# A change to a kernel

A Trainium2 kernel in raw Bass. Each change is traced through the code before it is run; then its result is given, and at the end why.

## The inputs

From the reference program:

~~~python
D_MODEL = 1024
BATCH = 1
SEQ = 256
DEPTH = 1
MLA_HEADS = 4
QK_NOPE = 128
QK_ROPE = 64
V_HEAD = 128
Q_LORA = 256
KV_LORA = 256
QK_HEAD = QK_NOPE + QK_ROPE
MLA_WIDTH = MLA_HEADS * V_HEAD
HG_HEADS = 4
HG_DK = 128
HG_DV = 128
HG_FDIM = HG_HEADS * HG_DK
HG_WIDTH = HG_HEADS * HG_DV
CHUNK = 64
D_MIX = MLA_WIDTH + HG_WIDTH
D_FF = -(-8 * D_MODEL // (3 * 256)) * 256
PLE_DIM = 256
ROPE_THETA = 10000.0
EPS = 1e-6
Q_BLOCK = 128
IN_SIZES = (Q_LORA, KV_LORA, QK_ROPE, HG_FDIM, HG_FDIM, HG_FDIM, HG_WIDTH, HG_WIDTH)
D_IN = sum(IN_SIZES)
IN_SPLITS = tuple(int(v) for v in np.cumsum(IN_SIZES)[:-1])
HEAD_DIM = 64
MOBA_HEADS = 8
FOX_HEADS = 8
A_WIDTH = MOBA_HEADS * HEAD_DIM
B_WIDTH = FOX_HEADS * HEAD_DIM
ROPE_DIM = HEAD_DIM // 4
ROPE_THETA_2 = 500000.0
MOBA_BLOCK = 256
MOBA_TOPK = 3
MOBA_Q_CHUNK = 64
FORGET_BIAS_CENTER = 3.0
PEER_HEADS = 8
PEER_NKEYS = 128
PEER_NEXPERTS = PEER_NKEYS * PEER_NKEYS
PEER_KEY_DIM = 256
PEER_HALF = PEER_KEY_DIM // 2
def setup_inputs(seed=0):
    out = dict(first_inputs(seed))
    for name, value in second_inputs(seed + 1).items():
        if name != "x":
            out[name + "_2"] = value
    return out
def setup_inputs(seed=0):
    import zlib
    import numpy as np
    out = dict(_drawn_inputs(seed))
    spreads = {}
    factors = {'g_qa': 5.759,
     'g_kva': 4.327,
     'g_qn': 5.474,
     'g_kn': 6.151,
     'lb_param': 5.772,
     'g_ple': 3.817,
     'norm_mix_g_2': 4.812,
     'norm_ffn_g_2': 14.702,
     'norm_final_g_2': 8.003}
    for name, (base, spread) in spreads.items():
        noise = np.random.default_rng([zlib.crc32(name.encode()), seed]).standard_normal(out[name].shape)
        drawn = base * np.exp(spread * noise) if base else spread * noise
        out[name] = __import__('jax').numpy.asarray(drawn.astype(out[name].dtype))
    for name, factor in factors.items():
        out[name] = (out[name] * factor).astype(out[name].dtype)
    return out
~~~

## The kernel

This version passes the check below. Parts that the changes do not touch are left out, as marked.

~~~python
from contextlib import ExitStack
import numpy as np
import concourse.bass as bass
from concourse import mybir
DT = mybir.dt
F = DT.float32
FR = DT.float32r
U32 = DT.uint32
ALU = mybir.AluOpType
ACT = mybir.ActivationFunctionType
AX = mybir.AxisListType.X
EPS = 1e-6
RAW, SPL = 4, 4
LOOK = 3
LAST = 4
FFT = 22
NE = 128
NP, NB = 47, 5
ORDER = list(range(NE - NP, NE)) + list(range(NE - NP - 1, -1, -1))
# ... lines 20 to 55 left out
        self.sem, self.n = sem, 0
    def up(self, instruction):
        instruction.then_inc(self.sem, 1)
        self.n += 1
        return self.n
# ... lines 61 to 65 left out
def two(a, n):
    return slice(a * n, a * n + a)
def program(nc, I, out):
    with ExitStack() as ctx:
        sems = {}
        def S(name):
            if name not in sems:
                sems[name] = ctx.enter_context(nc.semaphore("s_" + name))
            return sems[name]
        units = plan()
        index = {u: n for n, u in enumerate(units)}
        def nth(*unit):
            return index[unit]
# ... lines 79 to 93 left out
        st = sb("st", [128, 64])
# ... lines 95 to 103 left out
        B = [ctx.enter_context(nc.psum_tensor(f"bank{i}", [128, 512], F)) for i in range(8)]
# ... lines 105 to 251 left out
        h6 = sb("h6", [128, 2, 1024], F, GT0)
        sq6 = sb("sq6", [128, 2, 1024], F, GT0 + 8192)
        M = Area(R0, GT0 + 1024 * (NE - NP))
# ... lines 255 to 259 left out
        eq = sb("eq", [128, 2, 8, 16, 16], F, QH)
        SS = M.p
        ss = M("ss", [128, 2, 16, 128])
        s2 = M("s2", [128, 4, 128])
        sv = M("sv", [128, 2, 16, 16])
        si = M("si", [128, 2, 16, 16], U32)
        sif = M("sif", [128, 2, 16, 16])
        cand = M("cand", [128, 8, 112])
        bst = M("bst", [128, 2, 8, 16])
        pos_ = M("pos_", [128, 2, 8, 16], U32)
        PA = M.p
        pa = M("pa", [128, 4, 8, 16], U32)
        paf = M("paf", [128, 2, 4, 8, 16])
        ij = M("ij", [128, 2, 2, 8, 16])
        sm5 = M("sm5", [128, 16])
        tq = M("tq", [128, 2, 512])
        qs = [(sb(f"qsh{i}", [128, 1024], FR, a), sb(f"qsl{i}", [128, 1024], FR, b))
              for i, (a, b) in enumerate(((SS, SS + 4096), (SS + 8192, SS + 12288), (QH + 8192, QH + 12288),
                                          (QH + 4096, PA)))]
        Q0 = nth("T", "w_peer_q_2", 0, 512, 0)
        def parts_of(u):
            return qs[u - Q0] if Q0 <= u < Q0 + 4 else (wh[u % SPL], wl[u % SPL])
        def freed_by(u):
            if Q0 <= u < Q0 + 4:
                return Q0 - 8
            return u - (8 if Q0 + 4 <= u < Q0 + 8 else SPL) + 1
        def turned_at(t, i):
            if t == 4:
                return (0, 2, 1, 3)[i], (0, 2, 1, 3)[i]
            return (i if t in (1, 5) else 4 + i), i
        def tile(m):
            return 1 - m // 4, m % 2, m % 4 // 2, 128 * (m % 4 // 2 + 1)
        def parts_until(m):
            return 6 * (m // 4) + (0, 1, 2, 4)[m % 4]
        def built(n):
            return 4 * min(max(0, n - NP - 1), 64)
        def of_expert(n):
# ... lines 297 to 302 stand in the diff
            def fetch(dst, src, name):
                e.dma_start(dst, src).then_inc(S("in_" + name), 16)
            def weights(n):
                for u in range(loaded[0], n):
                    if u >= RAW:
                        e.wait_ge(S("lo"), u - RAW + 1)
                    e.dma_start(raw[u % RAW][:, :], I["wts"][u]).then_inc(S(f"raw{u % RAW}"), 16)
                loaded[0] = n
            loaded = [0]
            xi = I["x"].rearrange("a (q p) d -> p (a q) d", q=2)
            def fetch_x(q):
                for n in range(2):
                    c = two(512, n)
                    fetch(x[:, q, c], xi[:, q, c], f"x{q}{n}")
            fetch(grow[:, :], I["g_mix"], "g0")
            fetch_x(0)
            weights(2)
            fetch_x(1)
            weights(RAW)
            fetch(posi[:, :], I["positions"], "small")
            fetch(ifq[:, :], I["invf"], "small")
            fetch(lb[:, :, :], I["lb"], "small")
            fetch(gqa[:, :], I["g_qkva"], "small")
            fetch(gqk[:, :], I["g_qkn"], "small")
            fetch(gqkr[:, :, :], I["g_qkr"], "small")
            fetch(goutb[:, :], I["g_hgo"], "small")
            weights(nth("D", "w_o", 6))
            e.wait_ge(S("PT_ps"), 4)
            e.wait_ge(S("pv"), 2)
            fetch(gb2[:, :], I["g_ffn"], "ffn")
            fetch(ptok[:, :, :], I["p"].rearrange("a b (q p) d -> p (a b q) d", q=2), "ffn")
            weights(nth("E", "w_gate", 512))
            e.wait_ge(S("done"), nth("D", "w_o", 7) + 1)
            fetch(gpc[:, :], I["g_ple"], "later")
            fetch(gb4[:, :], I["norm_mix_g_2"], "later")
            fetch(wf[:, :, :], I["w_f"], "later")
            fetch(bf[:, :], I["b_forget_2"], "later")
            fetch(cs2[:, :, :, :], I["cs2"], "later")
            weights(nth("D", "w_out_2", 3))
            for w in range(2):
                e.wait_ge(S(f"b_lo{w}"), 2)
            fetch(gb5[:, :], I["norm_ffn_g_2"], "peer")
            fetch(sk[:, :, :], I["sk"], "peer")
            weights(nth("E", "w_peer_q_2", 1024))
            e.wait_ge(S("x"), 16)
            fetch(I["spill"], x[:, :, :], "spill")
            weights(nth("D", "peer_expert_v_2", ORDER[20]))
            e.wait_ge(S("G_ps"), 64)
            e.wait_ge(S("in_spill"), 16)
            fetch(x[:, :, :], I["spill"], "end")
# ... lines 353 to 368 stand in the diff
            def signal(instruction, name):
                ended[name] = ended.get(name, 0) + 1
                prev[0] = name
                instruction.then_inc(S(name), 1)
            def one_by_one():
                if prev[0]:
                    e.wait_ge(S(prev[0]), ended[prev[0]])
            def fill(o, v, name="pool"):
                one_by_one()
                signal(e.memset(o, v), name)
            def keep(o, op, v, pattern, mult, name="pool", base=0):
                one_by_one()
                signal(e.affine_select(out=o, in_=o, compare_op=op, fill=v, base=base, pattern=pattern,
                                       channel_multiplier=mult), name)
            def root(o, ms, made, n, name):
                e.wait_ge(S(made), n)
                one_by_one()
                signal(e.tensor_tensor(o, ms, mhalf[:, 0:o.free_size()], ALU.pow), name)
            def product(o, a, b, name, op=ALU.mult):
                one_by_one()
                signal(e.tensor_tensor(o, a, b, op), name)
            def norm(t):
                for q in range(2):
                    root(st[:, 4 + q:5 + q], st[:, 2 + q:3 + q], "ms", 2 * t + q + 1, "rs")
            fill(mhalf[:, :], -0.5)
            fill(ident[:, :], 0.0)
            keep(ident[:, :], ALU.not_equal, 1.0, [[-1, 128]], 1, "const")
            fill(qTr[:, :, :], 0.0)
            fill(kdz[:, :, :, :, :], 0.0)
            norm(0)
            fill(msk[:, :], 1.0)
            fill(msk[:, 0:1025:64], 0.0, "const")
            fill(MF[:, :, :], 1.0)
            keep(MF[:, 0, :], ALU.is_ge, 0.0, [[1, 128]], -1)
            keep(MF[:, 1, :], ALU.is_ge, 0.0, [[-1, 128]], 1)
            fill(MF[0:64, 0, 64:128], 0.0)
            fill(MF[64:128, 1, 0:64], 0.0, "const")
            fill(qz[:, :, :, :], 0.0, "const")
            root(st[:, 12:16], st[:, 40:44], "ms_1", 1, "rs_1")
# ... lines 408 to 410 left out
            for i in (1, 0):
                root(st[:, 32 + 8 * i:40 + 8 * i], st[:, 48 + 8 * i:56 + 8 * i], "ms_1", 3 - i, "rs_1")
# ... lines 413 to 442 left out
        def vector(e):
# ... lines 444 to 457 left out
            def mean(o, s, squares, n, count, made):
                e.wait_ge(S(squares), n)
                e.tensor_scalar(o, s, 1.0 / count, EPS, ALU.mult, ALU.add).then_inc(S(made), 1)
            def norm_mean(t, q):
                mean(st[:, 2 + q:3 + q], st[:, q:q + 1], "sq", 2 * t + q + 1, 1024, "ms")
            def half_sums(t, q):
                e.wait_ge(S("sq"), 2 * t + q + 1)
                e.tensor_scalar(st[:, 2 + q:3 + q], st[:, q:q + 1], st[:, 6 + q:7 + q], EPS, ALU.add,
                                ALU.add).then_inc(S("ms"), 1)
            def norm_scale(t, q, o, g):
# ... lines 468 to 470 left out
                for n in range(2):
# ... lines 472 to 474 left out
                    e.scalar_tensor_tensor(out=o[:, q, c], in0=x[:, q, c], scalar=st[:, 4 + q:5 + q],
                                           in1=g[:, c] if t else B[2 + n][:, :], op0=ALU.mult,
                                           op1=ALU.mult).then_inc(S("h"), 1)
            def turn_low(t, i):
                q, j = i // 2, i % 2
                o = (slice(None), slice(4 * j, 4 * j + 4), slice(128 * q, 128 * q + 128))
# ... lines 481 to 485 left out
            half_sums(0, 0)
# ... lines 487 to 491 left out
            half_sums(0, 1)
# ... lines 493 to 506 left out
            n = own.up(e.tensor_scalar(an2[:, :, 1, :], ang[:, :, 0, :], 0.15915494309189535, 0.25, ALU.mult, ALU.add))
            for v in (12582912.0, -12582912.0):
                e.wait_ge(own.sem, n)
                n = own.up(e.tensor_scalar(an2[:, :, :, :], an2[:, :, :, :], v, None, ALU.add))
            for c in (6.28125, 0.0019350051879882812, 3.019916050561733e-07):
                e.wait_ge(own.sem, n)
                n = own.up(e.scalar_tensor_tensor(out=ang[:, :, :, :], in0=an2[:, :, :, :], scalar=-c,
                                                  in1=ang[:, :, :, :], op0=ALU.mult, op1=ALU.add))
            e.wait_ge(own.sem, n)
            n = own.up(e.tensor_scalar(ang[:, :, 1, :], ang[:, :, 1, :], 1.5707963267948966, None, ALU.add))
# ... lines 517 to 527 left out
            n = own.up(e.tensor_tensor(lb1[:, :, :], lb[:, 0:2, :], lb[:, 2:4, :], ALU.add))
# ... lines 529 to 533 left out
            n_lb = own.up(e.tensor_scalar(lb2[:, :, :], lb1[:, :, :], -1.0, 1.0, ALU.mult, ALU.add))
# ... lines 535 to 540 left out
            mean(st[:, 40:44], st[:, 6:10], "sq_1", 4, 256, "ms_1")
# ... lines 542 to 544 left out
            for n in (0, 2, 1, 3):
                c = cq[:, n // 2, two(256, n % 2)]
                e.scalar_tensor_tensor(out=c, in0=c, scalar=st[:, 12 + n:13 + n], in1=gqa[:, two(256, n % 2)],
                                       op0=ALU.mult, op1=ALU.mult).then_inc(S("scaled"), 1)
            low(8)
            def gate(n):
# ... lines 551 to 555 left out
                e.tensor_scalar(f, f, lb2[:, d, i:i + 1], lb1[:, d, i:i + 1], ALU.mult, ALU.add).then_inc(S("f"), 1)
                e.wait_ge(S("f"), n + 1)
                e.tensor_scalar(kk[:, d, i, :], f, -1.0, 1.0, ALU.mult, ALU.add).then_inc(S("k"), 1)
# ... lines 559 to 576 left out
            def scan(d):
                b = sg[:, d, :, :].rearrange("p h t -> p (h t)")
                e.wait_ge(S("lf"), d + 1)
                if d == 0:
                    e.wait_ge(S("const"), 2)
                    e.tensor_tensor_scan(b, msk[:, 0:1024], b, 0.0, ALU.mult, ALU.add).then_inc(S("b"), 1)
                else:
                    e.tensor_tensor_scan(b[:, ::-1], msk[:, 1:1025][:, ::-1], b[:, ::-1], 0.0, ALU.mult,
                                         ALU.add).then_inc(S("b"), 1)
# ... lines 586 to 610 left out
            def states(d, i):
# ... lines 612 to 618 left out
                for c in steps:
# ... lines 620 to 624 left out
                    t = e.scalar_tensor_tensor(out=St[:, i, c + step, :], in0=St[:, i, c, :],
                                               scalar=dls[d][:, 4 * i + c:4 * i + c + 1], in1=p,
                                               op0=ALU.mult, op1=ALU.add)
# ... lines 628 to 639 left out
            def turned_by_angle(i, x1, x2, o, a, b, spread, made=None):
                for z, op in enumerate((ALU.subtract, ALU.add)):
# ... lines 642 to 660 left out
            def headed(i):
                s, o = st[:, 16 + 8 * i:24 + 8 * i], st[:, 48 + 8 * i:56 + 8 * i]
                if i:
                    mean(o, s, "sq_1", 12, 192, "ms_1")
                else:
                    e.wait_ge(S("sq_1"), 20)
                    e.tensor_scalar(o, s, 1.0, EPS * 192, ALU.mult, ALU.add).then_inc(S("ms_1"), 1)
            def keys_scaled(n):
# ... lines 669 to 671 left out
                e.tensor_tensor(k8, k8, bc(st[:, 40:48], 2, 128), ALU.mult).then_inc(S("scaled"), 1)
                e.tensor_tensor(kr4[:, :, :, :], bc(rk[:, :, :], 2, 4),
                                bc(st[:, 40:48].rearrange("p (q h) -> p q h", q=2), 3, 64), ALU.mult).then_inc(S("rope"), 1)
# ... lines 675 to 683 left out
            def top_score(n):
# ... lines 685 to 690 left out
                e.scalar_tensor_tensor(out=nm[:, q, 2 * hp:2 * hp + 2], in0=mx[:, q, 2 * hp:2 * hp + 2], scalar=-1.0,
                                       in1=st[:, 32 + n * 2:34 + n * 2], op0=ALU.mult, op1=ALU.mult).then_inc(S("nm"), 1)
# ... lines 693 to 704 left out
            def mixed_low(i, q):
                c = slice(128 * q, 128 * q + 128)
# ... lines 707 to 790 left out
            def out_mean(q):
                mean(dls[1][:, two(4, q)], st[:, 48 + 4 * q:52 + 4 * q], "sq_1", 24 + 4 * q, 128, "ms_1")
# ... lines 793 to 807 left out
            def add_x(last, after, q, base=0):
# ... lines 809 to 812 left out
                for n in range(2):
                    xs = x[:, q, two(512, n)]
                    e.tensor_tensor(xs, B[base + 2 * q + n][:, :], xs, ALU.add).then_inc(S("x"), 1)
# ... lines 816 to 836 left out
            for f in range(FFT):
# ... lines 838 to 840 left out
                if f < FFT - 1:
                    for i, s in enumerate((g, lo2[:, 1, :])):
                        e.wait_ge(S("lows"), 2 * f + i + 1)
                        e.tensor_tensor(s, B[b + i][:, 0:256], lo2[:, i, :], ALU.add).then_inc(S("sums"), 1)
# ... lines 845 to 878 left out
            def gated_in(q):
                for n in range(2):
# ... lines 881 to 885 left out
                    e.tensor_tensor(h2[:, q, c], h2[:, q, c], ppg[:, q, c], ALU.add).then_inc(S("h"), 1)
# ... lines 887 to 895 left out
            for q in range(2):
                for n in range(2):
# ... lines 898 to 900 left out
                    e.tensor_tensor(x[:, q, c], x[:, q, c], sgt[:, q, c], ALU.add).then_inc(S("x"), 1)
# ... lines 902 to 908 left out
            for q in range(2):
                e.wait_ge(S("rs"), 7 + q)
                e.tensor_scalar(dg[:, q, :], ident[:, :], st[:, 4 + q:5 + q], None, ALU.mult).then_inc(S("dg"), 1)
# ... lines 912 to 936 left out
            e.tensor_scalar(fl[:, :], fl[:, :], bf[:, 0:1], None, ALU.add).then_inc(S("f_dve"), 1)
# ... lines 938 to 941 left out
            e.tensor_scalar(f2[:, :], f2[:, :], 1.0, None, ALU.add).then_inc(S("f_dve"), 1)
# ... lines 943 to 947 left out
            n = own.up(e.scalar_tensor_tensor(out=fl[:, :], in0=f2[:, :], scalar=8.0, in1=fl[:, :], op0=ALU.mult,
                                              op1=ALU.add))
            e.wait_ge(S("const"), 6)
            e.wait_ge(own.sem, n)
            e.tensor_tensor_scan(cc[:, :], one8[0:72, :], fl[:, :], 0.0, ALU.mult, ALU.add).then_inc(S("f_dve"), 1)
# ... lines 953 to 956 left out
            def masked(m):
# ... lines 958 to 960 left out
                for p in range(q + 1):
                    e.wait_ge(S("score"), parts_until(m) + p + 1)
                    n = 2 if q else 4
                    e.tensor_tensor(scs[m % 4][:, n * p:n * p + n, 0:K],
                                    B[4 + (p if q else g)][:, :].rearrange("p (n k) -> p n k", n=n),
                                    bc(cmk[:, 256 - K:256], 1, n), ALU.add).then_inc(S("masked"), 1)
# ... lines 967 to 986 left out
            def branch_low(w, q):
                o = (slice(None), slice(4 * w, 4 * w + 4), slice(128 * q, 128 * q + 128))
# ... lines 989 to 991 left out
            def rotary(i, q):
# ... lines 993 to 1007 left out
                e.tensor_tensor(x2, rd2[:, :, :], re2[:, :, :], ALU.add).then_inc(S("rot"), 1)
            def gate_out(i):
# ... lines 1010 to 1012 left out
                for q in range(2):
                    e.tensor_scalar(dst[:, q, n0:n0 + 512], B[2 * (i % 2) + q][:, :], st[:, 4 + q:5 + q], None,
# ... lines 1015 to 1093 left out
            def merge(n):
                e.wait_ge(S("done"), nth("T", "w_branch_a_2", 512 * n, 512, 1) + 1)
                c = two(512, n)
                for q in range(2):
# ... lines 1098 to 1100 left out
                    e.tensor_tensor(sga[:, q, c], sga[:, q, c], sgb[:, q, c], ALU.add).then_inc(S("merged"), 1)
# ... lines 1102 to 1117 left out
            half_sums(4, 0)
# ... lines 1119 to 1123 left out
            half_sums(4, 1)
# ... lines 1125 to 1129 left out
            def sixteen(stage, jobs):
                n = own.n
                for i, (s, tmp, v, k) in enumerate(jobs):
# ... lines 1133 to 1136 left out
                    elif stage == 1:
                        own.up(e.max_index(k[:, 0:8], v[:, 0:8], s))
                    elif stage == 2:
                        own.up(e.match_replace(tmp, v[:, 0:8], s, -3.0e38))
                    elif stage == 3:
# ... lines 1142 to 1158 left out
            def pairs(q):
# ... lines 1160 to 1162 left out
                own.up(e.tensor_tensor(cand[:, :, 0:64].rearrange("p h (a b) -> p h a b", b=16),
                                       bc(v[:, :, 0, 0:4], 3, 16), bc(v[:, :, 1, :], 2, 4), ALU.add))
                n = own.up(e.tensor_tensor(cand[:, :, 64:112].rearrange("p h (a b) -> p h a b", b=4),
                                           bc(v[:, :, 0, 4:16], 3, 4), bc(v[:, :, 1, 0:4], 2, 12), ALU.add))
# ... lines 1167 to 1170 left out
            def ranks(q):
                p_, f = pos_[:, q, :, :], paf[:, q, :, :, :]
                e.wait_ge(own.sem, own.n)
                for k, (v, op) in enumerate(((4, ALU.logical_shift_right), (2, ALU.logical_shift_right),
# ... lines 1175 to 1179 left out
                n = own.up(e.tensor_scalar(f[:, 1, :, :], f[:, 1, :, :], -12.0, None, ALU.add))
# ... lines 1181 to 1189 left out
                n = own.up(e.tensor_tensor(f[:, 1, :, :], f[:, 2, :, :], f[:, 3, :, :], ALU.add))
                e.wait_ge(own.sem, n)
            def at_rank(q, a):
# ... lines 1193 to 1203 left out
                t = e.tensor_reduce(ij[:, a, q, :, :], eq[:, a, :, :, :], AX, ALU.add)
# ... lines 1205 to 1214 left out
            def gain_sum(q):
                b3, c8 = bst[:, q, :, :], sm5[:, 8 * q:8 * q + 8]
                e.wait_ge(S("ss"), 8 + q + 1)
                n = own.up(e.tensor_reduce(c8, b3, AX, ALU.add))
# ... lines 1219 to 1244 left out
            def one_hots(c):
# ... lines 1246 to 1252 left out
                if c % 2 == 0:
                    for k in range(4):
                        a = slice(4 * c + k, 4 * c + k + 1)
# ... lines 1256 to 1261 left out
                    e.tensor_tensor(g[:, 0:c], g[:, 0:c], ga[n % 4][:, 0:c], ALU.mult).then_inc(S("gated_2"), 1)
            def summed(n):
                u = us[n % 2][:, :]
                e.wait_ge(S("u_out"), n - NP)
                e.tensor_tensor(u, B[2 + n % 4][:, 0:256], u, ALU.add).then_inc(S("u_sum"), 1)
            low(nth("U", ORDER[NP]) + 2)
            for c in range(NB - 1):
                one_hots(c)
            for c in range(64):
                n = NP + 1 + c
                summed(n)
                low(nth("U", ORDER[n]) + 2)
                if c + NB - 1 < 64:
                    one_hots(c + NB - 1)
                gated(n)
                v = B[(0, 1, 6, 7)[c % 4]][:, :].rearrange("p (t i) -> p i t", t=4)
                g = gates[:, NE - 1 - n:NE, two(4, c)]
                e.wait_ge(S("gelu"), n + 1)
                e.wait_ge(S("G_out"), c + 1)
                e.tensor_tensor(g, v[:, NE - 1 - n:NE, :], g, ALU.mult).then_inc(S("G"), 1)
            def low_of(n):
                e.wait_ge(S("ah"), FFT + n + 1)
                a, b = of_expert(n)
                e.tensor_tensor(b, gates[:, ORDER[n], :], a.bitcast(F), ALU.subtract).then_inc(S("al"), 1)
            for n in range(NP + 65, NE - 2):
                summed(n)
                low(nth("U", ORDER[n]) + 2)
                gated(n)
                if n in (NE - 6, NE - 5):
                    low_of(n - NE + 6)
            for n in range(NE):
                low(nth("D", "peer_expert_v_2", ORDER[n]) + LOOK)
                if n + 2 < NE:
                    low_of(n + 2)
                if n in (1, 2):
                    summed(NE - 3 + n)
                    gated(NE - 3 + n)
# ... lines 1299 to 1308 stand in the diff
            half_sums(5, 0)
            add_end(0)
            norm_scale(5, 0, h6, gb6)
# ... lines 1312 to 1321 stand in the diff
                for u in range(highs[0], min(n + 1, len(units))):
                    e.wait_ge(S(f"raw{u % RAW}"), 16 * (u // RAW + 1))
                    if u >= SPL:
                        e.wait_ge(S("done"), freed_by(u))
                    if units[u][1] == "w_ple_gate":
                        k = units[u][2]
                        if k == 0:
                            e.wait_ge(S("in_later"), 80)
                        e.activation(wh[u % SPL][:, :], raw[u % RAW][:, :], ACT.Copy,
                                     scale=gpc[:, k:k + 1]).then_inc(S("hi"), 1)
                        continue
                    e.activation(parts_of(u)[0][:, :], raw[u % RAW][:, :], ACT.Copy).then_inc(S("hi"), 1)
                highs[0] = max(highs[0], n + 1)
            highs = [0]
            def copy(o, i):
                return e.activation(o, i, ACT.Copy)
            def half_squares(t, q, o):
                for n in range(2):
                    if t == 0:
                        e.wait_ge(S(f"in_x{q}{n}"), 16)
                    else:
                        e.wait_ge(S("x"), (12 if t == 4 else 16) + 2 * q + n + 1)
                    c = two(512, n)
                    a = e.activation(o[:, q, c], x[:, q, c], ACT.Square, scale=0.03125,
                                     accum_out=st[:, 6 * n + q:6 * n + q + 1])
                a.then_inc(S("sq"), 1)
            def norm_square(t, q, o):
                e.wait_ge(S("x"), (0, 2, 6, 10, 14, 18)[t] + 2 * q)
                e.activation(o[:, q, :], x[:, q, :], ACT.Square, accum_out=st[:, q:q + 1]).then_inc(S("sq"), 1)
            def turn_high(t, i):
                q, j = i // 2, i % 2
                b, n = turned_at(t, i)
                e.wait_ge(S("hT_ps"), 4 * t + n + 1)
                copy(hTh[:, 4 * j:4 * j + 4, 128 * q:128 * q + 128],
                     B[b][:, :].rearrange("p (k t) -> p k t", k=4)).then_inc(S("hT_hi"), 1)
            half_squares(0, 0, h)
            high(0)
# ... lines 1359 to 1361 left out
            half_squares(0, 1, h)
# ... lines 1363 to 1372 left out
            for n in (0, 1, 2, 3):
                e.wait_ge(S("cq"), n // 2 + 1)
                e.activation(sql[:, n, :], cq[:, n // 2, two(256, n % 2)], ACT.Square,
                             accum_out=st[:, 6 + n:7 + n]).then_inc(S("sq_1"), 1)
# ... lines 1377 to 1393 left out
            def head_squares(a, i):
# ... lines 1395 to 1402 left out
                for k in range(8):
                    e.activation(sqm[:, k, :], a8[:, k, :], ACT.Square,
                                 accum_out=st[:, 16 + 8 * i + k:17 + 8 * i + k]).then_inc(S("sq_1"), 1)
# ... lines 1406 to 1408 left out
            def nope_out(i, q):
                e.wait_ge(S("nope_ps"), 2 * i + q + 1)
                e.wait_ge(S("in_small"), 112)
                e.activation((qTn, kTn)[i][:, :, 128 * q:128 * q + 128],
                             B[(2, 6)[q] if i else 0][:, :].rearrange("p (h t) -> p h t", h=4), ACT.Copy,
                             scale=gqk[:, i:i + 1]).then_inc(S("nope"), 1)
            def rope_out(q):
                c = slice(128 * q, 128 * q + 128)
# ... lines 1417 to 1432 left out
            def from_middle(d):
# ... lines 1434 to 1437 left out
                e.activation(e2[:, :], t1[:, :], ACT.Exp, scale=-1.0).then_inc(S("e12"), 1)
            def to_end(d):
# ... lines 1440 to 1442 left out
                e.activation(e3[:, :], t1[:, :], ACT.Exp, scale=-1.0).then_inc(S("e4"), 1)
            def probs(n):
                q, hp = n // 2, n % 2
                e.wait_ge(S("nm"), n + 1)
                for a in range(2):
                    i = 2 * hp + a
                    t = e.activation(P[:, q, i, :], B[6 + hp][:, 256 * a:256 * a + 256], ACT.Exp,
                                     scale=st[:, 32 + 4 * q + i:33 + 4 * q + i],
                                     bias=nm[:, q, i:i + 1], accum_out=sm[:, q, i:i + 1])
# ... lines 1452 to 1455 left out
            def k_decayed_out(d, q):
# ... lines 1457 to 1459 left out
                elif q == 0:
# ... lines 1461 to 1550 left out
            for n in range(8):
                if n % 4 == 0:
                    e.wait_ge(S("o"), 3 + n // 4)
                e.activation(t1[:, two(128, n)], B[4 + n // 4][:, two(128, n % 4)], ACT.Square,
                             accum_out=st[:, 48 + n:49 + n]).then_inc(S("sq_1"), 1)
# ... lines 1556 to 1617 left out
            def gates_out(q):
# ... lines 1619 to 1623 left out
                for n in range(2):
                    e.activation(sgt[:, q, two(512, n)], B[2 * q + n][:, :], ACT.Sigmoid,
                                 scale=st[:, 4 + q:5 + q]).then_inc(S("ple_sig"), 1)
# ... lines 1627 to 1643 left out
            def t_out(n0, dst, made, b):
                e.wait_ge(S("done"), nth("T", "w_in_2", n0, 512, 3) + 1)
                e.wait_ge(S("rs"), 8)
                for q in range(2):
                    e.activation(dst[:, q, :], B[b + q][:, :], ACT.Copy, scale=st[:, 4 + q:5 + q]).then_inc(S(made), 1)
# ... lines 1649 to 1655 left out
            e.activation(f2[:, :], f2[:, :], ACT.Exp, scale=-1.0).then_inc(S("f_act"), 1)
# ... lines 1657 to 1662 left out
            def probs2(m):
                K = tile(m)[3]
                e.wait_ge(S("top"), m + 1)
                for n in range(4):
                    s, c = scs[m % 4][:, n, 0:K], 4 * m + n
                    t = e.activation(s, s, ACT.Exp, scale=0.125, bias=nm2[:, c:c + 1], accum_out=sm2[:, c:c + 1])
# ... lines 1669 to 1676 left out
            def rotary_out(i, q):
                v = B[6][:, :].rearrange("p (r t) -> p r t", r=4)
                c = slice(128 * q, 128 * q + 128)
# ... lines 1680 to 1763 left out
            half_squares(4, 0, h5)
# ... lines 1765 to 1767 left out
            half_squares(4, 1, h5)
# ... lines 1769 to 1785 left out
            for n in range(4, 16):
# ... lines 1787 to 1789 left out
                elif n in (5, 8, 12):
# ... lines 1791 to 1825 left out
            def one_hots(c):
# ... lines 1827 to 1831 left out
                for k in range(4):
                    t = 4 * c + k
                    i = own.up(e.activation(oi[m][:, k, :], iota[:, :], ACT.Abs, scale=-1.0, bias=iT[:, t:t + 1]))
                for k in range(4):
                    t = 4 * c + k
                    e.wait_ge(own.sem, i - 3 + k)
                    e.activation(oi[m][:, k, :], oi[m][:, k, :], ACT.Relu, scale=-2.0,
                                 bias=gT[:, t:t + 1]).then_inc(S("oi_act"), 1)
            for c in range(NB - 1):
                one_hots(c)
            gelu(NP)
            for c in range(64):
                n = NP + 1 + c
                block_out(n)
                if c + NB - 1 < 64:
                    one_hots(c + NB - 1)
                gelu(n)
                v = B[(0, 1, 6, 7)[c % 4]][:, :].rearrange("p (t i) -> p i t", t=4)
                e.wait_ge(S("G_ps"), c + 1)
                copy(gates[:, 0:NE - 1 - n, two(4, c)], v[:, 0:NE - 1 - n, :]).then_inc(S("G_out"), 1)
            def high_of(n):
                if n == 0:
                    e.wait_ge(S("G"), 64)
                elif n >= NP + 2:
                    e.wait_ge(S("gated_2"), n - NP - 1)
                if 2 <= n < 10:
                    e.wait_ge(S("done"), nth("U", ORDER[NE - 1]) + 1)
                elif n >= 10:
                    e.wait_ge(S("done"), nth("D", "peer_expert_v_2", ORDER[n - 8]) + 1)
                copy(of_expert(n)[0], gates[:, ORDER[n], :]).then_inc(S("ah"), 1)
            for n in range(NP + 65, NE - 2):
                block_out(n)
                gelu(n)
                if n in (NE - 6, NE - 5):
                    high_of(n - NE + 6)
            for n in range(NE):
                high(nth("D", "peer_expert_v_2", ORDER[n]) + LOOK)
                if n + 2 < NE:
                    high_of(n + 2)
                if n in (1, 2):
# ... lines 1872 to 1881 stand in the diff
            def begin(unit):
                n = nth(*unit)
                assert n == started[0], (unit, units[started[0]])
                started[0] += 1
                e.wait_ge(S("lo"), n + 1)
                return parts_of(n)
            started = [0]
            def unit_E(unit, o, turned=None):
                wh_, wl_ = begin(unit)
                for k in range(8):
                    c = two(128, k)
                    if turned is not None and k in (0, 4):
                        e.wait_ge(S("hT_lo"), 4 * turned + 3 + k // 4)
                    mm(o, wh_[:, c], hTh[:, k, :], k == 0, False)
                    mm(o, wh_[:, c], hTl[:, k, :], False, False)
                    t = mm(o, wl_[:, c], hTh[:, k, :], False, k == 7)
                t.then_inc(S("done"), 1)
            def unit_M(unit, bank, turned=None):
                wh_, wl_ = begin(unit)
                for k in range(8):
                    c = two(128, k)
                    if turned is not None and k in (0, 4):
                        e.wait_ge(S("hT_lo"), 4 * turned + 3 + k // 4)
                    if k == 7:
                        mm(bank[:, 0:256], wl_[:, c], hTh[:, k, :], False, False)
                    t = mm(bank[:, :], wh_[:, c], hTb[:, :, k, :], k == 0, k == 7)
                    if k < 7:
                        mm(bank[:, 0:256], wl_[:, c], hTh[:, k, :], False, False)
                t.then_inc(S("done"), 1)
            def part_T(held, bank, xh, xl, k0, width, q, first, last):
                for k in range(2):
                    c, s = slice(512 * k, 512 * k + width), two(128, q)
                    mm(bank[:, 0:width], xh[:, k0 + k, s], held[0][:, c], first and k == 0, False)
                    mm(bank[:, 0:width], xh[:, k0 + k, s], held[1][:, c], False, False)
                    t = mm(bank[:, 0:width], xl[:, k0 + k, s], held[0][:, c], False, last and k == 1)
                return t
            def unit_T(unit, banks, xh, xl, k0, width, first, last, turned=None):
                held = begin(unit)
                for q in range(2):
                    if turned is not None:
                        e.wait_ge(S("hT_lo"), 4 * turned + 2 * q + 1 + k0 // 4)
                    t = part_T(held, banks[q], xh, xl, k0, width, q, first, last)
                t.then_inc(S("done"), 1)
            def unit_K(unit, o):
                wh_, wl_ = begin(unit)
                for k in range(8):
                    c = two(64, k)
                    mm(o, wh_[:, c], hTh[:, k, :], k == 0, False)
                    mm(o, wh_[:, c], hTl[:, k, :], False, False)
                    t = mm(o, wl_[:, c], hTh[:, k, :], False, k == 7)
                t.then_inc(S("done"), 1)
            def part_D(held, xh, xl, base, q, first, last):
                s = two(128, q)
                for a, b, f, z in ((xh, held[0], first, False), (xh, held[1], False, False), (xl, held[0], False, last)):
                    for n in range(2):
                        t = mm(B[base + 2 * q + n][:, :], a[:, s], b[:, two(512, n)], f, z)
                return t
            def unit_D(unit, xh, xl, base, first, last, half=False):
                held = begin(unit)
                for q in range(2):
                    t = part_D(held, xh, xl, base, q, first, last)
# ... lines 1943 to 1961 left out
            for n in range(2):
                mm(B[2 + n][:, :], one1[:, :], grow[:, two(512, n)], True, True).then_inc(S("g_ps"), 1)
# ... lines 1964 to 1976 left out
            def gate(n):
# ... lines 1978 to 1980 left out
                elif n in (4, 5):
# ... lines 1982 to 2000 left out
            def heads_turned(a, i, q):
# ... lines 2002 to 2008 left out
                elif q == 1:
# ... lines 2010 to 2019 left out
            def score(n):
# ... lines 2021 to 2026 left out
                for a in range(2):
                    i = 2 * hp + a
                    o = B[6 + hp][:, two(256, a)]
                    mm(o, qTn[:, i, two(128, q)], kTn[:, i, :], True, False)
                    p = mm(o, qTr[:, i, two(128, q)], kTr[:, hp, :], False, True)
# ... lines 2032 to 2041 left out
            def attend(q):
                e.wait_ge(S("PT0"), q + 1)
                e.wait_ge(S("PT1"), q + 1)
                for i in range(4):
                    for kc in range(2):
                        p = mm(B[6][:, two(128, i)], PT[:, q, kc, i, :], va[:, kc, i, :], kc == 0, kc == 1)
                p.then_inc(S("pv"), 1)
            def inner(d, q):
# ... lines 2050 to 2053 left out
                elif d == 1:
                    e.wait_ge(S("St"), 4)
                for i in range(4):
                    c = slice(256 * i + 128 * q, 256 * i + 128 * q + 128)
                    p = mm(B[3][:, two(128, i)], e2[:, c], e1[:, c], True, True)
                p.then_inc(S("A_ps"), 1)
            def k_turned(d, q):
# ... lines 2061 to 2063 left out
                elif q == 1:
                    e.wait_ge(S("At"), 2)
                four(B[2 + 4 * d + q], lambda k: e3[:, 256 * k + 128 * q:256 * k + 128 * q + 128], "kd_ps")
            def states(d, i):
# ... lines 2068 to 2073 left out
                for c in (0, 1, 2) if d == 0 else (3, 2, 1):
                    p = mm(B[2 + 4 * d + i % 2][:, two(128, c)], kdz[:, c // 2, c % 2, i, :], vt[:, c // 2, two(128, i)],
                           True, True)
                p.then_inc(S("S_ps"), 1)
            def output(d, q):
# ... lines 2079 to 2081 left out
                for i in range(4):
                    o = B[4 + q][:, two(128, i)]
                    last = d == 1 and i == 3
                    mm(o, At[:, q, i, :], vt[:, q, two(128, i)], d == 0 and i == 0, False)
                    for par in range(2):
                        ch = 2 * q + par
                        if ch != (0 if d == 0 else 3):
                            p = mm(o, qz[:, par, i, two(128, q)], St[:, i, ch, :], False, last and
# ... lines 2090 to 2107 left out
            def by_halves(name, ks, lh, ll, first, last, at, base=0):
                held = []
                for q in range(2):
                    at(q, -1)
                    s = two(128, q)
                    for i, k in enumerate(ks):
                        if q == 0:
                            held.append(begin(("D", name, k)))
                        wh_, wl_ = held[i]
                        f, z = first and i == 0, last and i == len(ks) - 1
                        for a, b, f_, z_ in ((lh, wh_, f, False), (lh, wl_, False, False), (ll, wh_, False, z)):
                            for n in range(2):
                                t = mm(B[base + 2 * q + n][:, :], a(k)[:, s], b[:, two(512, n)], f_, z_)
                        if q:
                            t.then_inc(S("done"), 1)
                        elif last and i == len(ks) - 1:
# ... lines 2124 to 2192 left out
            for k in range(4):
# ... lines 2194 to 2198 left out
                elif k == 3:
# ... lines 2200 to 2211 left out
            def output_ready(q, i):
                if i == -1:
                    e.wait_ge(S("t_lo"), 5 + q)
                elif q == 0 and i == 1:
                    mixed(1, 1)
                elif q == 0 and i == 3:
# ... lines 2218 to 2251 left out
            def down_ready(q, i):
                if q == 0 and i < 2:
                    e.wait_ge(S("al"), FFT - 1 + i)
                elif q == 1 and i == 1:
# ... lines 2256 to 2258 left out
            def gate_ready(q, i):
                if i == -1:
                    e.wait_ge(S("hT_lo"), 9 + 2 * q)
                elif q == 0 and i == 1:
# ... lines 2263 to 2266 left out
            def embedded(q, i):
# ... lines 2268 to 2270 left out
                elif q == 1 and i == 2:
# ... lines 2272 to 2275 left out
            for q in range(2):
                e.wait_ge(S("ple_sig"), 2 * q + 2)
                for k in range(3):
# ... lines 2279 to 2285 left out
                    elif k:
# ... lines 2287 to 2289 left out
            for n in range(4):
                unit_E(("E", "w_in_2", 2048 + 128 * n), B[(4, 5, 2, 3)[n]][:, 0:256])
                if n == 1:
                    e.wait_ge(S("dg"), 2)
                    e.wait_ge(S("const"), 6)
                    for q in range(2):
                        p = mm(B[6][:, two(128, q)], one8[:, 0:128], dg[:, q, :], True, True)
                    p.then_inc(S("rb_ps"), 1)
                if n == 1:
                    e.wait_ge(S("f_dve"), 1)
                    o = B[7][0:72, 0:256]
                    for k in range(8):
                        mm(o, wfh[:, k, :], hTh[:, k, :], k == 0, False)
                        mm(o, wfl[:, k, :], hTh[:, k, :], False, False)
                        p = mm(o, wfh[:, k, :], hTl[:, k, :], False, k == 7)
                    p.then_inc(S("f_ps"), 1)
            def score2(m):
# ... lines 2307 to 2312 left out
                elif m == 1:
                    e.wait_ge(S("kqb"), 8)
                elif m == 4:
# ... lines 2316 to 2318 left out
                elif m >= 4:
                    e.wait_ge(S("masked"), 6)
                for hp in range(2):
                    b, c = (B[4 + hp], 0) if q else (B[4 + g], 256 * hp)
                    for a in range(2):
                        o = b[:, c + K * a:c + K * a + K]
                        n = 2 * g + hp
                        p = mm(o, qz_[:, n, a, two(128, q)], kTb[:, a, n, 0:K] if w else kTa[:, n, 0:K], True, True)
# ... lines 2327 to 2332 left out
            def attend2(m):
# ... lines 2334 to 2344 left out
                for n in range(4):
                    i = 4 * g + n
                    for kc in range(q + 1):
                        p = mm(B[7][:, two(64, i)], PT2[m % 4][:, n, kc, :], v[:, kc, two(64, i)], kc == 0, kc == q)
# ... lines 2349 to 2462 left out
            def summed(q, i):
                if i == -1 and q == 0:
                    e.wait_ge(S("hT_lo"), 20)
                elif q == 1 and i == 2:
                    turn_x(0)
                elif q == 1 and i == 3:
# ... lines 2469 to 2474 left out
            for q in range(2):
                for k in range(4):
# ... lines 2477 to 2482 left out
                    elif k == 3:
# ... lines 2484 to 2486 left out
                    elif q == 1 and k == 1:
                        queries_turned(0)
            def ranked(i):
# ... lines 2490 to 2492 left out
                for q in range(2):
                    if i:
                        e.wait_ge(S("ss"), 2 * i + q - 1)
                    for m in range(4 * i, 4 * i + 4):
                        p = mm(B[6 + q][:, two(128, m % 4)], qh[:, m, two(128, q)], sk[:, m, :], True, True)
                    p.then_inc(S("ss_ps"), 1)
            for n in range(4, 16):
# ... lines 2500 to 2504 left out
                elif n == 5:
                    ranked(0)
                elif n in (8, 12):
# ... lines 2508 to 2517 left out
            for n in range(1, NP):
                early(n)
            e.wait_ge(S("ss"), 8)
            e.wait_ge(S("best"), 5)
            for q in range(2):
                for a in range(2):
                    e.transpose(B[6][:, 256 * a + 128 * q:256 * a + 128 * q + 128],
                                ij[:, a, q, :, :].rearrange("p h k -> p (h k)"), ident[:, :])
                p = e.transpose(B[7][:, two(128, q)], bst[:, q, :, :].rearrange("p h k -> p (h k)"), ident[:, :])
            p.then_inc(S("ss_ps"), 1)
            early(NP)
            for c in range(64):
                early(NP + 1 + c)
                m, b = c % NB, B[(0, 1, 6, 7)[c % 4]]
                e.wait_ge(S("oj"), c + 1)
                if c % 2:
                    e.wait_ge(S("oi_act"), 2 * c + 2)
                else:
                    e.wait_ge(S("oi"), 2 * c + 4)
                if c >= 4:
                    e.wait_ge(S("G"), c - 3)
                elif c == 2:
                    e.wait_ge(S("ss"), 11)
                for k in range(4):
                    p = mm(b[:, two(128, k)], oj[m][:, k, :], oi[m][:, k, :], True, True)
                p.then_inc(S("G_ps"), 1)
            for n in range(NP + 65, NE):
                early(n)
            for n in range(NE - LAST):
                if n == 0:
                    e.wait_ge(S("G"), 64)
                    e.wait_ge(S("gelu"), NE - 2)
                e.wait_ge(S("al"), FFT + n + 1)
                unit_D(("D", "peer_expert_v_2", ORDER[n]), *of_expert(n), 0, n == 0, False)
            held = []
            for n in range(NE - LAST, NE):
                e.wait_ge(S("al"), FFT + n + 1)
# ... lines 2555 to 2565 stand in the diff
        def _(e):
            sync(e)
        @block.vector
        def _(e):
            vector(e)
        @block.scalar
        def _(e):
            scalar(e)
        @block.gpsimd
        def _(e):
            gpsimd(e)
        @block.tensor
        def _(e):
            tensor(e)
def layout(inputs):
    a = {n: np.asarray(v) for n, v in inputs.items()}
    units = plan()
    w = np.zeros((len(units), 128, 1024), np.float32)
    for n, u in enumerate(units):
        if u[0] == "U":
            e = a["peer_expert_u_2"][0, 128 * u[1]:128 * u[1] + 128]
            w[n] = e.reshape(128, 8, 128).transpose(2, 1, 0).reshape(128, 1024)
            continue
        m = a[u[1]][0]
        if u[0] == "E":
            w[n] = m[:, u[2]:u[2] + 128].reshape(8, 128, 128).transpose(1, 0, 2).reshape(128, 1024)
        elif u[0] == "K":
            w[n, :, 0:512] = m[:, u[2]:u[2] + 64].reshape(8, 128, 64).transpose(1, 0, 2).reshape(128, 512)
        elif u[0] == "T":
            s = m[256 * u[4]:256 * u[4] + 256, u[2]:u[2] + u[3]].reshape(2, 128, u[3]).transpose(1, 0, 2)
            w[n].reshape(128, 2, 512)[:, :, 0:u[3]] = s
        else:
            w[n] = m[128 * u[2]:128 * u[2] + 128]
    rows = lambda v: np.ascontiguousarray(np.broadcast_to(v.reshape(1, -1), (128, v.size)))
    k = {"wts": w, "x": a["x"], "p": a["p"]}
    k["g_mix"] = np.ascontiguousarray(a["g_mix"].reshape(1, 1024))
    for n in ("g_ffn", "g_hgo", "norm_mix_g_2", "norm_ffn_g_2", "norm_final_g_2"):
        k[n] = rows(a[n])
# ... lines 2604 to 2631 left out
~~~

## The check

Each version is built for the chip and then run in the instruction-level simulator with its race detector on. The run must end, and the outputs must be finite and agree with the reference within bounds. A version can fail by a data race, a semaphore race, a deadlock, NaN or inf, wrong values, a read of memory that it has not written, or a refusal by the build. The simulator fills memory that was never written with NaN and refuses most reads of bytes that still belong to an earlier tile.

## Change 1, to the kernel above

~~~diff
--- before.py
+++ after.py
@@ -297,6 +297,10 @@
             if n < 2:
                 return ah[n][:, :], al[n][:, :]
             return hTh[:, (n - 2) % 8, :], hTl[:, (n - 2) % 8, :]
+        ENDS = (slice(0, 512), slice(512, 768), slice(768, 1024))
+        CUT = 448
+        def end_of(c):
+            return B[2 + ENDS.index(c)][:, 0:c.stop - c.start]
         hs = (h, h2, h2, h2, h5)
         gains_of = (None, gb2, None, gb4, gb5)
         def sync(e):
@@ -353,16 +357,12 @@
             fetch(gb6[:, :], I["norm_final_g_2"], "end")
             weights(len(units))
             o3 = out.rearrange("a (q p) d -> p (a q) d", q=2)
-            for q in range(2):
-                for n in range(2):
-                    if q == 0:
-                        e.wait_ge(S("h"), 16 + n + 1)
-                    elif n == 0:
-                        e.wait_ge(S("out_act"), 1)
-                    else:
-                        e.wait_ge(S("out_dve"), 1)
-                    fetch(o3[:, q, two(512, n)], h6[:, q, two(512, n)], "out")
-            e.wait_ge(S("in_out"), 64)
+            for n in range(2):
+                e.wait_ge(S("h"), 16 + n + 1)
+                fetch(o3[:, 0, two(512, n)], h6[:, 0, two(512, n)], "out")
+            e.wait_ge(S("out_dve"), 1)
+            fetch(o3[:, 1, CUT:1024], h6[:, 1, CUT:1024], "out")
+            e.wait_ge(S("in_out"), 48)
         def gpsimd(e):
             ended = {}
             prev = [None]
@@ -1299,10 +1299,12 @@
             e.wait_ge(S("in_end"), 32)
             def add_end(n):
                 e.wait_ge(S("half"), 9 + n)
-                c = two(512, n)
-                e.tensor_tensor(x[:, 1, c], B[2 + n][:, :], x[:, 1, c], ALU.add).then_inc(S("x"), 1)
+                c, b = ENDS[n], end_of(ENDS[n])
+                if n == 1:
+                    c, b = two(512, 1), B[3][:, :]
+                e.tensor_tensor(x[:, 1, c], b, x[:, 1, c], ALU.add).then_inc(S("x"), 1)
             def weighted_end(n):
-                c = two(512, n)
+                c = ENDS[n]
                 e.wait_ge(S("x"), 19 + n)
                 e.tensor_tensor(h6[:, 1, c], x[:, 1, c], gb6[:, c], ALU.mult).then_inc(S("xg"), 1)
             add_x(len(units) - 1, 8, 0)
@@ -1312,10 +1314,17 @@
             weighted_end(0)
             add_end(1)
             weighted_end(1)
-            half_sums(5, 1)
+            e.wait_ge(S("sq"), 13)
+            n = own.up(e.tensor_scalar(st[:, 11:12], st[:, 1:2], st[:, 7:8], EPS, ALU.add, ALU.add))
+            e.wait_ge(S("x"), 20)
+            add_end(2)
+            weighted_end(2)
+            e.wait_ge(S("sq"), 14)
+            e.wait_ge(own.sem, n)
+            e.tensor_scalar(st[:, 3:4], st[:, 11:12], st[:, 9:10], None, ALU.add).then_inc(S("ms"), 1)
             e.wait_ge(S("rs"), 12)
-            e.wait_ge(S("xg"), 2)
-            e.tensor_scalar(h6[:, 1, 512:1024], h6[:, 1, 512:1024], st[:, 5:6], None, ALU.mult).then_inc(S("out_dve"), 1)
+            e.wait_ge(S("xg"), 3)
+            e.tensor_scalar(h6[:, 1, CUT:1024], h6[:, 1, CUT:1024], st[:, 5:6], None, ALU.mult).then_inc(S("out_dve"), 1)
         def scalar(e):
             own = Count(S("act"))
             def high(n):
@@ -1872,10 +1881,18 @@
                     block_out(NE - 3 + n)
                     gelu(NE - 3 + n)
             half_squares(5, 0, sq6)
-            half_squares(5, 1, sq6)
+            for n, c in enumerate(ENDS):
+                e.wait_ge(S("x"), 19 + n)
+                k = (1, 7, 9)[n]
+                e.activation(sq6[:, 1, c], x[:, 1, c], ACT.Square, scale=0.03125,
+                             accum_out=st[:, k:k + 1]).then_inc(S("sq"), 1)
             e.wait_ge(S("rs"), 12)
             e.wait_ge(S("xg"), 1)
-            e.activation(h6[:, 1, 0:512], h6[:, 1, 0:512], ACT.Copy, scale=st[:, 5:6]).then_inc(S("out_act"), 1)
+            e.activation(h6[:, 1, 0:CUT], h6[:, 1, 0:CUT], ACT.Copy, scale=st[:, 5:6]).then_inc(S("out_act"), 1)
+            e.wait_ge(S("out_act"), 1)
+            e.dma_start(out.rearrange("a (q p) d -> p (a q) d", q=2)[:, 1, 0:CUT], h6[:, 1, 0:CUT]).then_inc(
+                S("out_half"), 16)
+            e.wait_ge(S("out_half"), 16)
         def tensor(e):
             def mm(o, l, r, first, last):
                 return e.matmul(o, l, r, start=first, stop=last, skip_group_check=True)
@@ -2555,11 +2572,11 @@
                 held.append(begin(("D", "peer_expert_v_2", ORDER[n])))
                 t = part_D(held[-1], *of_expert(n), 0, 0, False, n == NE - 1)
             t.then_inc(S("half"), 1)
-            for i in range(2):
+            for c in ENDS:
                 for n in range(NE - LAST, NE):
                     (xh, xl), (wh_, wl_) = of_expert(n), held[n - NE + LAST]
-                    for a, b in ((xh, wh_), (xh, wl_), (xl, wh_)):
-                        t = mm(B[2 + i][:, :], a[:, 128:256], b[:, two(512, i)], False, False)
+                    for a, b, f in ((xh, wh_, c == ENDS[2] and n == NE - LAST), (xh, wl_, False), (xl, wh_, False)):
+                        t = mm(end_of(c), a[:, 128:256], b[:, c], f, False)
                 t.then_inc(S("half"), 1)
         block = ctx.enter_context(nc.Block())
         @block.sync
~~~

### Trace

1. The hunks in order.
- Hunk 1 adds `ENDS` (0:512, 512:768, 768:1024), `CUT = 448` and `end_of`, which gives `B[2][:, 0:512]`, `B[3][:, 0:256]` and `B[4][:, 0:256]`.
- Hunk 2 (sync): three stores on `in_out` with a final wait for 48. The wait on `out_act` goes.
- Hunk 3 (vector): `add_end` and `weighted_end` use `ENDS`. For n == 1 the add covers 512:1024 from `B[3][:, :]`.
- Hunk 4 (vector): `half_sums(5, 1)` becomes two sums over `st` columns 1, 7, 11, 9, 3. It adds `add_end(2)`, `weighted_end(2)`, and scales `h6[:, 1, 448:1024]` after `xg` 3.
- Hunk 5 (scalar): three Square activations into `st` columns 1, 7, 9, a scale of `h6[:, 1, 0:448]`, and a store on the new semaphore `out_half`.
- Hunk 6 (tensor): the q = 1 tail runs over three pieces, gives three `half` increments, and sets `start` once in bank 4.

2. Tensor tail, by hand. `unit_D(..., 0, n == 0, False)` for n = 0..123 accumulates q = 1 columns 0:512 in `B[2]` and columns 512:1024 in `B[3]`. The last four experts are then added per piece.
- ENDS[0]: `B[2][:, 0:512]`, f False, then `half` = 9.
- ENDS[1]: `B[3][:, 0:256]`, weights 512:768, f False, then `half` = 10.
- ENDS[2]: `B[4][:, 0:256]`, weights 768:1024, f True at n = 124 on the first product only, then `half` = 11.

The base of 8 agrees with `add_x(len(units) - 1, 8, 0)` and `9 + n`. The Trainium skill, "PSUM — Partial Sum Buffer", states that the first flag clears the written-bits of the bank containing the output and no other. So `B[3][:, 256:512]` keeps experts 0..123 of columns 768:1024, and bank 4 holds only experts 124..127. Shapes are [128, 256] fp32, inside one bank. `ENDS.index(c)` and `c == ENDS[2]` compare slices by value.

3. Are the values complete? `add_end(1)` adds all of `B[3]` into `x[:, 1, 512:1024]`: the full sum for 512:768, the 124-expert sum for 768:1024. `add_end(2)` adds `B[4][:, 0:256]` into `x[:, 1, 768:1024]`. Every expert is counted once in every column.

4. Does the vector engine read a bank while the PE writes it? `add_end(0)` waits `half` 9 and reads bank 2 while the PE writes banks 3 and 4. `add_end(1)` waits `half` 10 and reads bank 3 while the PE writes bank 4 only. `add_end(2)` waits `half` 11. Each increment sits on the last matmul of its piece, and the same page says matmuls complete in program order, so the three reads are covered.

5. Is bank 4 free when the PE starts writing it? Earlier readers are `summed(n)` on `B[2 + n % 4]` and the scalar `block_out`/`gelu`, whose bodies are left out. The last `summed` calls are n = 126 (bank 4) and 127, issued at loop trips 1 and 2, more than 120 trips before the tail. The PE waits `al` at `FFT + n + 1` for n up to 127. `low_of(127)` runs at trip 125, and it first waits `ah` at FFT + 128 from the scalar engine. On vector, `summed(126)` is followed by `gated(126)`; on scalar, `high_of` waits `gated_2` at `n - NP - 1`, which reaches 79 for n = 127. With `gated` starting at n = 48, count 79 is `gated(126)`. The waits inside `gated` and `gelu` are not printed. The printed chain puts the bank 4 write behind work that follows those reads.

6. Semaphore `x`. From `half_squares` (16 + 2q + n + 1), `add_x` gives 17 and 18. Then `add_end(0)` gives 19, `add_end(1)` gives 20 and `add_end(2)` gives 21. The scalar loop waits 19, 20, 21, and `weighted_end` waits the same values. `add_end(2)` reads and writes `x[:, 1, 768:1024]`, which `add_end(1)` wrote on the same engine; the wait for `x` 20 in `weighted_end(1)` already orders the pair, and `e.wait_ge(S("x"), 20)` directly before it repeats that wait. The square of 512:768 after `x` 20 and `weighted_end(1)` touch columns that `add_end(2)` does not write.

7. Semaphore `sq`. `half_sums(5, 0)` waits 2·5 + 0 + 1 = 11, produced by `half_squares(5, 0)`. The three new activations give 12, 13, 14 into columns 1, 7, 9. The vector wait for 13 precedes the read of columns 1 and 7. One wait covers both, since a single engine increments and the activation giving 12 was issued first on a strict FIFO queue. No cycle arises: 13 needs `x` 20, issued before the wait; 14 needs `x` 21, issued before the wait for 14.

8. The statistic. Column 11 = col 1 + col 7 + EPS, column 3 = col 11 + col 9. With scale 1/32 each square carries 1/1024, so the total is the mean plus EPS. Column 11 is written by the `own.up` instruction and read after `e.wait_ge(own.sem, n)`. Column 9 is read after `sq` 14. Its earlier use is the `sq_1` stage (`6 + n`, read by `mean(st[:, 40:44], st[:, 6:10], ...)`), far upstream through semaphores. `ms` still increments once, to 12, so `root` for t = 5, q = 1 gives `rs` 12. Rebinding `n` in the vector body does not touch `add_end`, whose `n` is a parameter. The two pointer scalars share dtype fp32 in SBUF.

9. Final scaling of `h6[:, 1, :]`. `xg` counts 1 (0:512), 2 (512:768), 3 (768:1024). Scalar waits `xg` 1 and scales 0:448. Vector waits `xg` 3 and scales 448:1024, which includes 448:512 from `weighted_end(0)`, covered by the count. The two ranges are disjoint and together cover 1024 columns.

10. Stores. Sync issues two q = 0 stores and one for 448:1024 after `out_dve`: 3 × 16 = 48, and it waits only for the full count. The scalar engine waits `out_act` 1 on its own activation before its `dma_start`, then waits 16 on `out_half`, a fresh semaphore. The Trainium skill, "DMA: Bandwidth & Descriptors", allows plain copies from the ACT queue. The DRAM ranges do not overlap. One semaphore is added; the total cannot be formed.

11. Weighing. No printed line leaves an access unordered, a wait unmet or a column short. The riskiest new access is the second update of `x[:, 1, 768:1024]` in `add_end(2)`, closed by the waits for `x` 20. Next is the new write to bank 4, ordered through the `al` waits on partly unprinted lines. The forecast is that the version passes.

Verdict before the run: it passes the check (chance of passing: 85 in 100).

### Result

The version passed the check. It also gave the right result on a Trainium2 chip.

## Why change 1 passed

A near version failed with a data race:

~~~text
PsumBankConflict: PSUM bank conflict (core 0): DVE READ(bank3) and the earlier PE WRITE(bank3) both use PSUM bank 3, partitions 0-31, and nothing orders them: the earlier instruction is PE instruction #7572 and engine DVE is only synchronized with PE instructions through #7560.
Prior Instruction I-16818 :  PE Matmult out=[dt.float32@bank3_set+256:[[512, 128], [1, 256]]] in=[dt.float32r@wh0_55_set+768:[[1024, 128], [1, 256]], dt.float32r@hTb_50_set+3456:[[4096, 128], [1, 128]]] start_tensor_calc=False stop_tensor_calc=False tile_size=(128, 128) tile_position=(0, 0)  update:S[s_half]++1
[cut]
~~~

From that version to this one:

~~~diff
--- before.py
+++ after.py
@@ -301,6 +301,5 @@
         CUT = 448
         def end_of(c):
-            b, n = divmod(c.start, 512)
-            return B[2 + b][:, n:n + c.stop - c.start]
+            return B[2 + ENDS.index(c)][:, 0:c.stop - c.start]
         hs = (h, h2, h2, h2, h5)
         gains_of = (None, gb2, None, gb4, gb5)
@@ -1301,6 +1300,8 @@
             def add_end(n):
                 e.wait_ge(S("half"), 9 + n)
-                c = ENDS[n]
-                e.tensor_tensor(x[:, 1, c], end_of(c), x[:, 1, c], ALU.add).then_inc(S("x"), 1)
+                c, b = ENDS[n], end_of(ENDS[n])
+                if n == 1:
+                    c, b = two(512, 1), B[3][:, :]
+                e.tensor_tensor(x[:, 1, c], b, x[:, 1, c], ALU.add).then_inc(S("x"), 1)
             def weighted_end(n):
                 c = ENDS[n]
@@ -1316,4 +1317,5 @@
             e.wait_ge(S("sq"), 13)
             n = own.up(e.tensor_scalar(st[:, 11:12], st[:, 1:2], st[:, 7:8], EPS, ALU.add, ALU.add))
+            e.wait_ge(S("x"), 20)
             add_end(2)
             weighted_end(2)
@@ -2574,6 +2576,6 @@
                 for n in range(NE - LAST, NE):
                     (xh, xl), (wh_, wl_) = of_expert(n), held[n - NE + LAST]
-                    for a, b in ((xh, wh_), (xh, wl_), (xl, wh_)):
-                        t = mm(end_of(c), a[:, 128:256], b[:, c], False, False)
+                    for a, b, f in ((xh, wh_, c == ENDS[2] and n == NE - LAST), (xh, wl_, False), (xl, wh_, False)):
+                        t = mm(end_of(c), a[:, 128:256], b[:, c], f, False)
                 t.then_inc(S("half"), 1)
         block = ctx.enter_context(nc.Block())
~~~

The weak place is bank 3 while the PE runs the third tail piece. The deciding rule comes from the Trainium skill, "PSUM — Partial Sum Buffer": two engines in one bank and quadrant collide even on disjoint columns. The message applies the same rule.

The near `end_of` used `divmod(c.start, 512)`, which put 512:768 in `B[3][:, 0:256]` and 768:1024 in `B[3][:, 256:512]`. I-16818 writes `bank3_set+256` from weights at `+768` and increments `s_half`, so it ends the third piece. The vector engine is synchronized through #7560, 12 short of #7572, which matches 4 experts × 3 matmuls. The cut message does not name the read; it is likely `add_end(1)`, which waits only for `half` 10. The near version on a chip: not run.

`return B[2 + ENDS.index(c)][:, 0:c.stop - c.start]` moves that piece to bank 4, so after `half` 10 the PE writes bank 3 no more. Two edits keep the values right, and a third repeats a wait:
- `c, b = two(512, 1), B[3][:, :]` collects experts 0..123 of columns 768:1024.
- `c == ENDS[2] and n == NE - LAST` starts a fresh group in bank 4.
- `e.wait_ge(S("x"), 20)` repeats, for the second add into `x[:, 1, 768:1024]`, the wait for `x` 20 that `weighted_end(1)` already makes on the vector engine.

The trace in hindsight. The forecast was right. Step 4 decided it: `add_end(1)` reads bank 3 while the PE writes bank 4 only. Step 11 ranked the `x` 20 wait as riskiest and omitted this bank pair, the one the near version broke.

Step 5 rested on the left-out body of `gated`. Its "count 79 is `gated(126)`" was a guess: `built(48)` is 0 and `high_of(49)` waits for count 1, so count 79 is likely `gated(127)`, a later point that leaves the ordering intact. Step 2's base of 8 rested on left-out `add_x` lines.

The pass settles the semaphore total, and with the race detector on it settles, for the simulator, the bank 4 reuse.

To carry over. When a matmul tail is split into pieces so that another engine can read one piece early, check which PSUM bank each later piece writes, since different columns of one bank still collide. If a piece moves to a fresh bank, check its start flag and that the partial sum left in the old bank is still added once.
